# A change to a kernel

A Trainium2 kernel in Tile. Each change is traced through the code before it is run; then its result is given, and at the end why.

## The inputs

From the reference program:

~~~python
D_MODEL = 2048
BATCH = 1
SEQ = 256
DEPTH = 1
N_META = 16
BLOCK_Q = 128
D_MIX = D_MODEL
D_ATTN = D_MIX // 2
D_CONV = D_MIX - D_ATTN
ATTN_HEAD_DIM = 128
N_ATTN_HEADS = D_ATTN // ATTN_HEAD_DIM
CONV_GROUP_DIM = 128
N_CONV_GROUPS = D_CONV // CONV_GROUP_DIM
GROUP_DIM = 128
N_GROUPS = D_MIX // GROUP_DIM
CONV_WIDTH = 3
D_FF = -(-8 * D_MODEL // (3 * 256)) * 256
D_IN = 3 * D_ATTN + 3 * D_CONV + N_ATTN_HEADS
EPS = 1e-6
NEG = -1e30
GRID_W = 64
CTX_LEN = 256
MLA_HEADS = 8
MLA_NOPE = 128
MLA_ROPE = 64
MLA_V = 128
MLA_Q_RANK = 512
MLA_KV_RANK = 512
MLA_SCALE = (MLA_NOPE + MLA_ROPE) ** -0.5
ROPE_BASE = 10000.0
NA_HEADS = 4
NA_HEAD_DIM = 128
NA_KH = 8
NA_KW = 16
NA_SCALE = NA_HEAD_DIM ** -0.5
FN_GROUPS = 4
FN_CH = 128
MLA_WIDTH = MLA_HEADS * MLA_V
NA_WIDTH = NA_HEADS * NA_HEAD_DIM
FN_WIDTH = FN_GROUPS * FN_CH
MIX_WIDTH = MLA_WIDTH + NA_WIDTH + FN_WIDTH
IN_SPLITS = (MLA_Q_RANK, MLA_KV_RANK, MLA_ROPE, NA_WIDTH, NA_WIDTH, NA_WIDTH, FN_WIDTH)
def setup_inputs(seed=0):
    out = dict(first_inputs(seed))
    for name, value in second_inputs(seed + 1).items():
        if name != "x":
            out[name + "_2"] = value
    return out
def setup_inputs(seed=0):
    import zlib
    import numpy as np
    out = dict(_drawn_inputs(seed))
    spreads = {}
    factors = {'out_gain': 3.505,
     'norm_ffn': 4.808,
     'final_norm': 2.731,
     'g_attn_2': 8.0,
     'g_ffn_2': 4.315,
     'g_q_2': 8.0,
     'g_kv_2': 8.0,
     'na_rpb_2': 8.0,
     'conv_b_2': 4.97,
     'g_final_2': 2.781}
    for name, (base, spread) in spreads.items():
        noise = np.random.default_rng([zlib.crc32(name.encode()), seed]).standard_normal(out[name].shape)
        drawn = base * np.exp(spread * noise) if base else spread * noise
        out[name] = __import__('jax').numpy.asarray(drawn.astype(out[name].dtype))
    for name, factor in factors.items():
        out[name] = (out[name] * factor).astype(out[name].dtype)
    return out
~~~

## The kernel

This version passes the check below. Parts that the changes do not touch are left out, as marked.

~~~python
from contextlib import ExitStack
import numpy as np
import concourse.bacc as bacc
import concourse.bass as bass
import concourse.tile as tile
from concourse import mybir
from concourse.bass_utils import run_bass_kernel_spmd
F32 = mybir.dt.float32
F32R = mybir.dt.float32r
AF = mybir.ActivationFunctionType
ALU = mybir.AluOpType
AX = mybir.AxisListType
P = 128
D = 2048
KT = 16
S = 256
NM = 16
TX = S + NM
FF = 44
EPS = 1e-6
NEG = -1e30
NAS = 128 ** -0.5
MLAS = 192 ** -0.5
THIRDS = [(0, 16), (16, 30), (30, 44)]
MOD_PER_NS = 0.27e-3
LN_EXP = "natural_log_exp_and_others"
U = 8
BUFS = {
    "m0": 1, "m1": 1, "m2": 1, "m3": 1, "m4": 1, "m5": 1, "n4": 3, "s2a": 2, "s2b": 2, "s1a": 2, "s1b": 2,
    "s1c": 5, "gr": 2, "gv": 1, "gt": 1, "kr": 1, "nm": 2, "ll": 2, "mx": 2, "ca": 1, "cb": 1, "cc": 1,
}
PHASES = {"w1": 130, "w2": 264, "w3": 122, "w4": 264}
COLS = {}
def _cols():
    o = 0
    for name, n in (
        ("norm_mix", 16), ("out_gain", 16), ("norm_ffn", 16), ("final_norm", 16), ("g_attn", 16),
        ("g_ffn", 16), ("g_final", 16), ("g_q", 4), ("g_kv", 4), ("conv_w", 24), ("conv_w_2", 264),
        ("conv_b_2", 88), ("b_mod", 96), ("b_f", 1),
    ):
        COLS[name] = o
        o += n
    return o
NCOLS = _cols()
class Meter:
    def __init__(self, engine, cost):
        self.engine, self.cost, self.t = engine, cost, 0.0
    def __getattr__(self, name):
        f = getattr(self.engine, name)
        def call(*args, **kw):
            self.t += self.cost(name, args, kw)
            return f(*args, **kw)
        return call
def _free(ap):
    n = 1
    for x in ap.shape[1:]:
        n *= x
    return n
def _dve_cost(name, args, kw):
    out = args[0] if args else kw["out"]
    if name == "memset":
        return 0.0
    n = _free(args[1]) if name == "tensor_reduce" else _free(out)
    return 65 + n / (1.92 if name == "tensor_scalar" else 0.96)
def _pe_cost(name, args, kw):
    rhs = kw.get("rhs", args[1] if len(args) > 1 else None)
    n = _free(rhs)
    if name == "transpose":
        return 110.0
    if rhs.dtype == F32R:
        return 213.0 if n < 256 else 2 + n / 2.4
    return 8 + 4 * n / 2.4
class Stream:
    RAW = 4
    BUFS = 4
    LOOK = 3
    def __init__(self, nc, vector, ctx, tc, drams, hook):
# ... lines 78 to 80 left out
        self.raw_pool = ctx.enter_context(tc.tile_pool(name="wraw", bufs=self.RAW))
        self.w_pool = ctx.enter_context(tc.tile_pool(name="wsplit", bufs=self.BUFS))
# ... lines 83 to 87 left out
        self.raw = {}
        self.units = {}
    def load(self, n):
        while self.loaded < min(n, len(self.drams)):
            name, c = self.drams[self.loaded]
            t = self.raw_pool.tile([P, U, P], F32, tag="raw", name="raw")
            self.nc.sync.dma_start(out=t, in_=self.dr[name][c])
            self.raw[self.loaded] = t
            self.loaded += 1
    def prep(self, u):
        while self.prepped <= min(u, len(self.drams) - 1):
            v = self.prepped
            self.load(v + 1)
            src = self.raw.pop(v)
            wh = self.w_pool.tile([P, U, P], F32R, tag="wh", name="wh")
            wl = self.w_pool.tile([P, U, P], F32R, tag="wl", name="wl")
            self.nc.scalar.copy(wh, src)
            self.vector.tensor_tensor(wl, src, wh.bitcast(F32), op=ALU.subtract)
            self.units[v] = (wh, wl)
            self.units.pop(v - self.BUFS, None)
            self.load(v + 1 + self.RAW)
            self.prepped += 1
            self.hook()
    def take(self, key, look=None):
        u, i = divmod(self.pos, U)
        self.order[self.drams[u][0]].append(key)
        self.prep(u + (self.LOOK if look is None else look))
        self.pos += 1
        wh, wl = self.units[u]
        return wh, wl, i
    def pad(self):
        while self.pos % U:
            self.order[self.drams[self.pos // U][0]].append(None)
            self.pos += 1
def body(tc, d, ctx):
    nc = tc.nc
    V, A, T, G = Meter(nc.vector, _dve_cost), nc.scalar, Meter(nc.tensor, _pe_cost), nc.gpsimd
    const = ctx.enter_context(tc.tile_pool(name="const", bufs=1))
    big = ctx.enter_context(tc.tile_pool(name="big", bufs=1))
    scr = ctx.enter_context(tc.tile_pool(name="scr", bufs=1))
    pp = ctx.enter_context(tc.tile_pool(name="pp", bufs=3, space=bass.MemoryType.PSUM))
    ps2 = ctx.enter_context(tc.tile_pool(name="ps2", bufs=2, space=bass.MemoryType.PSUM))
    ps1 = ctx.enter_context(tc.tile_pool(name="ps1", bufs=1, space=bass.MemoryType.PSUM))
    tasks = []
    def tick():
        for g in list(tasks):
            try:
                next(g)
            except StopIteration:
                tasks.remove(g)
    def go(g):
        if next(g, tasks) is not tasks:
            tasks.append(g)
    def drain_until(act, k):
        while k not in act.done:
            tick()
    def drain():
        while tasks:
            tick()
    def pj():
        return pp.tile([P, 512], F32, tag="pj", name="pj")
    def st(shape, tag, dt=F32):
        return scr.tile(shape, dt, tag=tag, name=tag, bufs=BUFS[tag])
    MODW = 1024
# ... lines 152 to 156 left out
    modx = const.tile([P, 2, 96], F32, name="modx")
    modc = const.tile([P, 2, 32], F32, name="modc")
# ... lines 159 to 173 left out
    def mod_load():
        i = mod["i"]
        while mod["ld"] < min(i + 3, len(mod_list)) and mod_list[mod["ld"]][:2] == mod_list[i][:2]:
            mod_load_one()
# ... lines 178 to 203 left out
    def mod_one():
        next(mod["gen"], None)
    def hook():
        tick()
        V.t = max(V.t, T.t - 3000)
        if mod["on"] and mod["i"] < len(mod_list):
            while V.t + 1000 < T.t and mod["i"] < len(mod_list) and mod["n"] < (T.t - mod["t0"]) * MOD_PER_NS:
                t = V.t
                mod_one()
                if V.t == t:
                    break
                mod["n"] += 1
    ws = Stream(nc, V, ctx, tc, d, hook)
    cols = const.tile([P, NCOLS], F32, name="cols")
    A.preload_act_table_set(LN_EXP)
    nc.sync.dma_start(out=cols, in_=d["cols"])
    resid = const.tile([P, KT, TX], F32, name="resid")
    xr = resid[:, :, NM:TX]
    for g in range(4):
        nc.sync.dma_start(out=resid[:, 4 * g:4 * g + 4, :], in_=d["xT"][:, 4 * g:4 * g + 4, :])
        ws.load(g + 1)
    ident = const.tile([P, P], F32, name="ident")
    nc.sync.dma_start(out=ident, in_=d["ident"])
    ones = const.tile([P, P], F32, name="ones")
    V.memset(ones, 1.0)
    def col(name, i, n=1):
        o = COLS[name] + i
        return cols[:, o:o + n]
    class Act:
        def __init__(self, parts):
            self.parts = parts
            self.t = []
            self.done = set()
            for tl, n in parts:
                self.t += [(tl, i) for i in range(n)]
        def h(self, k, a=None, b=None):
            tl, i = self.t[k]
            return tl[:, i, 0, a:b]
        def l(self, k, a=None, b=None):
            tl, i = self.t[k]
            return tl[:, i, 1, a:b]
    def slots_a(n):
        return Act([
            (big.tile([P, 8, 2, n], F32R, tag="A1", name="A1"), 8),
            (big.tile([P, 4, 2, n], F32R, tag="A2a", name="A2a"), 4),
            (big.tile([P, 4, 2, n], F32R, tag="A2b", name="A2b"), 4),
        ])
    def slots_b(n):
        return Act([
            (big.tile([P, 8, 2, n], F32R, tag="B1", name="B1"), 8),
            (big.tile([P, 8, 2, n], F32R, tag="B2", name="B2"), 8),
        ])
    def split_from(act, k, src):
        h = act.h(k)
        A.copy(h, src)
        V.tensor_tensor(act.l(k), src, h.bitcast(F32), op=ALU.subtract)
        act.done.add(k)
    def mm3(out, tk, act, k, a, b, start, stop):
        wh, wl, i = tk
        assert k in act.done
        T.matmul(out, lhsT=wh[:, i, :], rhs=act.h(k, a, b), start=start, stop=False)
        T.matmul(out, lhsT=wh[:, i, :], rhs=act.l(k, a, b), start=False, stop=False)
        T.matmul(out, lhsT=wl[:, i, :], rhs=act.h(k, a, b), start=False, stop=stop)
    def proj(keys, act, ks, a, b, mid=None):
        pss = [pj() if i < 3 else ps2.tile([P, 512], F32, tag="S", name="S") for i in range(len(keys))]
        for n, k in enumerate(ks):
            for (w, c), ps in zip(keys, pss):
                mm3(ps[:, :b - a], ws.take((w, k, c)), act, k, a, b, n == 0, n == len(ks) - 1)
            if mid is not None:
                mid(n)
        return pss
    def proj_nat(w, act, nk, toks, c0, look=None, taken=None):
        pss = [pj() for _ in toks]
        for k in range(nk):
            if taken is None:
                tk = [ws.take((w, k, c0 + c)) for c in range(4)]
            else:
                tk = taken[k]
            wh, wl, i = tk[0]
            assert i % 4 == 0
            for t, ps in zip(toks, pss):
                xh, xl = act.h(k, P * t, P * t + P), act.l(k, P * t, P * t + P)
                T.matmul(ps, lhsT=xh, rhs=wh[:, i:i + 4, :], start=k == 0, stop=False)
                T.matmul(ps, lhsT=xh, rhs=wl[:, i:i + 4, :], start=False, stop=False)
                T.matmul(ps, lhsT=xl, rhs=wh[:, i:i + 4, :], start=False, stop=k == nk - 1)
        return pss
    def po(shape=(P, 512)):
        return ps1.tile(list(shape), F32, tag="po", name="po")
    def rsqrt(v, out):
        t = st([P, v.shape[-1]], "gt")
        A.activation(out, v, AF.Ln)
        A.activation(out, out, AF.Exp, scale=-0.5)
        A.activation(t, out, AF.Square)
        V.scalar_tensor_tensor(out=t, in0=t, scalar=-0.5, in1=v, op0=ALU.mult, op1=ALU.mult)
        V.scalar_tensor_tensor(out=out, in0=t, scalar=1.5, in1=out, op0=ALU.add, op1=ALU.mult)
    def rstd_of(ps, n, out):
        v = st([P, out.shape[-1]], "gv")
        V.tensor_scalar(v, ps, 1.0 / n, EPS, op0=ALU.mult, op1=ALU.add)
        rsqrt(v, out)
    h1 = slots_b(TX)
    acc = const.tile([P, 512], F32, name="acc")
    accs = st([P, TX], "s2b")
    def x_prep(k):
        g = col("norm_mix", k)
        h = h1.h(k)
        A.activation(h, resid[:, k, :], AF.Copy, scale=g)
        V.scalar_tensor_tensor(
            out=h1.l(k), in0=resid[:, k, :], scalar=g, in1=h.bitcast(F32), op0=ALU.mult, op1=ALU.subtract
        )
        h1.done.add(k)
        x = resid[:, k, :]
        if k == 0:
            G.tensor_tensor(acc[:, :TX], x, x, op=ALU.mult)
        elif k < 10:
            sq = st([P, TX], "s1c")
            G.tensor_tensor(sq, x, x, op=ALU.mult)
            G.tensor_tensor(acc[:, :TX], acc[:, :TX], sq, op=ALU.add)
        elif k == 10:
            A.activation(accs, x, AF.Square)
        else:
            sq = st([P, TX], "s1b")
            A.activation(sq, x, AF.Square)
            V.tensor_tensor(accs, accs, sq, op=ALU.add)
    rstds = st([P, 2, TX], "kr")
    rstd, rstd_sq = rstds[:, 0, :], rstds[:, 1, :]
    def x_stat():
        ps = po()
        T.matmul(ps[:, :TX], lhsT=ones, rhs=accs, start=True, stop=False)
        T.matmul(ps[:, :TX], lhsT=ones, rhs=acc[:, :TX], start=False, stop=True)
        rstd_of(ps[:, :TX], D, rstd)
        A.activation(rstd_sq, rstd, AF.Square)
    for k in range(KT):
        x_prep(k)
        if k in (0, 2, 5):
            ws.prep(ws.prepped)
    masks = st([P, 144 + TX], "cc")
    nc.sync.dma_start(out=masks, in_=d["masks"])
    mask0, mask1 = masks[:, 0:144], masks[:, 144:]
    sel = st([8, 8 * P], "ca")
    nc.sync.dma_start(out=sel, in_=d["sel"])
    csums = st([8, 2, 256 + TX], "cb")
    csum = [csums[:, 0, :], csums[:, 1, :]]
    V.memset(csums[:, :, 0:256], 0.0)
    y1 = slots_a(S)
    ALLK = list(range(KT))
    cs_box = {}
    def f_evac(ps):
        ft = st([8, 3, TX], "n4")
        fw = st([8, 2, TX], "n4")
        z, t, s = (ft[:, i, :] for i in range(3))
        w, q = fw[:, 0, :], fw[:, 1, :]
        V.tensor_tensor(z, ps[0:8, :TX], rstd[0:8, :], op=ALU.mult)
        V.tensor_scalar(z, z, col("b_f", 0)[0:8], None, op0=ALU.add)
        yield
        A.activation(t, z, AF.Abs)
        A.activation(t, t, AF.Tanh, scale=0.5)
        A.preload_act_table_set(LN_EXP)
        yield
        V.tensor_scalar(s, t, 3.0, None, op0=ALU.add)
        V.reciprocal(s, s)
        V.tensor_scalar(t, t, -1.0, 1.0, op0=ALU.mult, op1=ALU.add)
        V.tensor_tensor(s, s, t, op=ALU.mult)
        V.tensor_tensor(w, s, s, op=ALU.mult)
# ... lines 367 to 370 left out
        V.scalar_tensor_tensor(out=q, in0=q, scalar=1.0, in1=s, op0=ALU.add, op1=ALU.mult)
        V.tensor_scalar(z, z, 0.0, None, op0=ALU.min)
# ... lines 373 to 384 left out
    def gnorm(z, sq, j):
        yield
        yield
        yield
        ps = po()
        T.matmul(ps[:, :S], lhsT=ones, rhs=sq, start=True, stop=True)
        r = st([P, S], "gr")
        rstd_of(ps[:, :S], P, r)
        yield
        V.scalar_tensor_tensor(out=z, in0=z, scalar=col("out_gain", j), in1=r, op0=ALU.mult, op1=ALU.mult)
        split_from(y1, j, z)
    def attn1(h, q, hd):
        while "t" not in cs_box:
            yield
        for _ in range(4 if h == 0 else 2):
# ... lines 400 to 403 left out
        for i, n in ((0, 144), (1, TX)):
            ps = ps2.tile([P, 512], F32, tag="S", name="S")
# ... lines 406 to 408 left out
        tv = po()
        T.transpose(tv[:, 0:128], vt[:, 16:144], ident)
        T.transpose(tv[:, 128:256], vt[:, 144:272], ident)
        T.transpose(tv[0:16, 256:384], vt[:, 0:16], ident)
        vn = st([P, 384], "s2a")
        prob = []
        nm = st([P, 2], "nm")
        l = st([P, 2], "ll")
        for i, n in ((0, 144), (1, TX)):
            p = hd[:, 3 * TX:3 * TX + n] if i == 0 else hd[:, 2 * TX:3 * TX]
            V.tensor_tensor_reduce(
                p, sc[i][:, :n], mask0 if i == 0 else mask1, -1.0, -NEG * 10, ALU.add, ALU.min, nm[:, i:i + 1]
            )
            prob.append(p)
        A.copy(vn[:, 0:256], tv[:, 0:256])
        A.copy(vn[0:16, 256:384], tv[0:16, 256:384])
        for i, n in ((0, 144), (1, TX)):
            A.activation(
                prob[i], prob[i], AF.Exp, bias=nm[:, i:i + 1], scale=-1.0, accum_out=l[:, i:i + 1]
            )
        V.reciprocal(l, l)
# ... lines 430 to 433 left out
        t0 = ps2.tile([P, 512], F32, tag="T", name="T0")
        t1 = ps2.tile([P, 512], F32, tag="T", name="T1")
        T.transpose(t0[:, 0:128], prob[0][:, 16:144], ident)
        T.transpose(t0[:, 128:256], prob[1][:, 16:144], ident)
        T.transpose(t0[:, 256:384], prob[1][:, 144:272], ident)
        T.transpose(t1[0:16, 0:128], prob[0][:, 0:16], ident)
        T.transpose(t1[0:16, 128:256], prob[1][:, 0:16], ident)
        ptm = st([P, 512 + 128], "s2b")
        pt, pm = ptm[:, 0:384], ptm[0:16, 384:640]
        A.copy(pt, t0[:, :384])
        V.tensor_copy(pm, t1[0:16, :256])
        yield
        ps = po()
        T.matmul(ps[:, :S], lhsT=vn[:, 0:128], rhs=pt[:, 0:256], start=True, stop=False)
        T.matmul(ps[:, :S], lhsT=vn[0:16, 256:384], rhs=pm, start=False, stop=False)
        T.matmul(ps[:, 128:256], lhsT=vn[:, 128:256], rhs=pt[:, 256:384], start=False, stop=True)
        o = st([P, S], "s1b")
        sq = st([P, S], "s1c")
        A.copy(o, ps[:, :S])
        A.activation(sq, ps[:, :S], AF.Square)
        yield from gnorm(o, sq, h)
    def q_evac(ps):
        q = st([P, S], "s1a")
        V.scalar_tensor_tensor(out=q, in0=ps[:, :S], scalar=NAS, in1=rstd[:, NM:], op0=ALU.mult, op1=ALU.mult)
        return q
    def kv_evac(ps, t):
        V.tensor_tensor(t, ps[:, :TX], rstd, op=ALU.mult)
    def head_tile():
        return st([P, 4 * TX], "n4")
    def first_group():
        pss = [pj() for _ in range(3)]
        keys = [("w_in_f", 0), ("w_in", 0), ("w_in", 8)]
        rng = [(0, TX), (NM, TX), (0, TX)]
        for k in ALLK:
            for (w, c), (a, b), ps in zip(keys, rng, pss):
                mm3(ps[:, :b - a], ws.take((w, k, c)), h1, k, a, b, k == 0, k == KT - 1)
            if k == 13:
                x_stat()
        return pss
    pf, pq, pk = first_group()
    q = q_evac(pq)
    hd = head_tile()
    kv_evac(pk, hd[:, 0:TX])
    go(f_evac(pf))
    mod["on"] = True
    mod["t0"] = T.t
    for h in range(8):
        if h > 0:
            q = q_evac(proj([("w_in", h)], h1, ALLK, NM, TX)[0])
            hd = head_tile()
            kv_evac(proj([("w_in", 8 + h)], h1, ALLK, 0, TX)[0], hd[:, 0:TX])
        kv_evac(proj([("w_in", 16 + h)], h1, ALLK, 0, TX)[0], hd[:, TX:2 * TX])
        go(attn1(h, q, hd))
    def conv_mix(ps, gc, u, y, box, j):
        V.tensor_tensor(u, ps[:, :258], gc, op=ALU.mult)
        V.tensor_tensor(u, u, rstd_sq[:, 14:TX], op=ALU.mult)
        yield
        A.activation(y, u[:, 2:258], AF.Copy, scale=col("conv_w", 16 + j))
        yield
        V.scalar_tensor_tensor(out=y, in0=u[:, 1:257], scalar=col("conv_w", 8 + j), in1=y, op0=ALU.mult, op1=ALU.add)
        V.scalar_tensor_tensor(out=y, in0=u[:, 0:256], scalar=col("conv_w", j), in1=y, op0=ALU.mult, op1=ALU.add)
        V.tensor_tensor(y, y, rstd[:, NM:], op=ALU.mult)
        box.append(y)
    def conv_out(ps, box, j):
        while not box:
            yield
        y = box[0]
        z = st([P, S], "s1b")
        sq = st([P, S], "s1c")
        V.tensor_tensor(z, ps[:, :S], y, op=ALU.mult)
        yield
        A.activation(sq, z, AF.Square)
        yield from gnorm(z, sq, 8 + j)
    for j in range(8):
        ps = proj([("w_in", 32 + j)], h1, ALLK, 14, TX)[0]
        cv = st([P, 3, TX], "n4")
        gc, u, y = cv[:, 0, :258], cv[:, 1, :258], cv[:, 2, :S]
        A.copy(gc, ps[:, :258])
        box = []
        go(conv_mix(proj([("w_in", 40 + j)], h1, ALLK, 14, TX)[0], gc, u, y, box, j))
        go(conv_out(proj([("w_in", 24 + j)], h1, ALLK, NM, TX)[0], box, j))
    ws.pad()
    hf = slots_b(S)
    def acc_add(sq, first):
        if first:
            V.tensor_copy(acc[:, :S], sq)
        else:
            V.tensor_tensor(acc[:, :S], acc[:, :S], sq, op=ALU.add)
    def out1_evac(ps, j):
# ... lines 523 to 525 left out
        h = hf.h(j)
        sq = st([P, S], "s1c")
        A.activation(h, xr[:, j, :], AF.Copy, scale=g)
        A.activation(sq, xr[:, j, :], AF.Square)
        yield
        V.scalar_tensor_tensor(
            out=hf.l(j), in0=xr[:, j, :], scalar=g, in1=h.bitcast(F32), op0=ALU.mult, op1=ALU.subtract
        )
        hf.done.add(j)
        acc_add(sq, j == 0)
    def groups_first(n, first):
        yield list(range(first))
        for j in range(first, n):
            yield [j]
    mod["on"] = False
    for js in groups_first(KT, 5):
        mod["on"] = len(js) == 1
        mid = (lambda n: drain() if n == 14 else None) if len(js) > 1 else None
        pss = proj([("w_out", j) for j in js], y1, ALLK, 0, S, mid)
        for j, ps in zip(js, pss):
            go(out1_evac(ps, j))
    ws.pad()
    rf = st([P, S], "kr")
    def ffn1_stat():
        ps = po()
        T.matmul(ps[:, :S], lhsT=ones, rhs=acc[:, :S], start=True, stop=True)
        rstd_of(ps[:, :S], D, rf)
    def g_evac(ps, g):
        t = g["t"] = st([P, S], "s1b")
        V.tensor_tensor(t, ps[:, :S], rf, op=ALU.mult)
        yield
        A.activation(t, t, AF.Silu)
        yield
        V.tensor_tensor(t, t, rf, op=ALU.mult)
        g["done"] = True
    def u_evac(ps, g, act, i):
        while "done" not in g:
            yield
        g = g["t"]
        V.tensor_tensor(g, ps[:, :S], g, op=ALU.mult)
        yield
        h = act.h(i)
        A.copy(h, g)
        yield
        V.tensor_tensor(act.l(i), g, h.bitcast(F32), op=ALU.subtract)
        act.done.add(i)
    mod["ln"] = False
    act = slots_a(S)
    acc2 = acc
    def down1_evac(ps, j, last):
        V.tensor_tensor(xr[:, j, :], xr[:, j, :], ps[:, :S], op=ALU.add)
        if last:
            yield
            sq = st([P, 512], "s2a")
            A.activation(sq[:, 0:S], xr[:, j, :], AF.Square)
            A.activation(sq[:, S:], xr[:, j, :], AF.Square, scale=col("final_norm", j))
            yield
            if j == 0:
                V.tensor_copy(acc2, sq)
            else:
                V.tensor_tensor(acc2, acc2, sq, op=ALU.add)
    ctx_state = {}
    def mod_finish_a():
        for t, n in ((modx, 96), (modc, 32)):
            V.tensor_tensor(t[:, 0, 0:32], t[:, 0, 0:32], t[:, 1, 0:32], op=ALU.add)
            V.tensor_tensor(t[:, 0, 0:32], t[:, 0, 0:32], col("b_mod", 0, 32), op=ALU.add)
            V.scalar_tensor_tensor(
                out=t[:, 1, 0:16], in0=t[:, 0, 16:32], scalar=1.0, in1=col("g_attn", 0, 16),
                op0=ALU.add, op1=ALU.mult,
            )
    def mod_finish_b():
        V.tensor_tensor(modx[:, 0, 32:96], modx[:, 0, 32:96], modx[:, 1, 32:96], op=ALU.add)
        V.tensor_tensor(modx[:, 0, 32:96], modx[:, 0, 32:96], col("b_mod", 32, 64), op=ALU.add)
        V.scalar_tensor_tensor(
            out=modx[:, 1, 64:80], in0=modx[:, 0, 64:80], scalar=1.0, in1=col("g_ffn", 0, 16),
            op0=ALU.add, op1=ALU.mult,
        )
    def norm_group(src, r, gt, go_, sht, sho, dst, g):
        t = st([P, 4, S], "n4")
        rb = r.unsqueeze(1).to_broadcast([P, 4, S])
        V.tensor_tensor(t, src, rb, op=ALU.mult)
        yield
        for i in range(4):
            k = 4 * g + i
            A.activation(
                t[:, i, :], t[:, i, :], AF.Identity,
                scale=gt[:, go_ + k:go_ + k + 1], bias=sht[:, sho + k:sho + k + 1],
            )
            A.copy(dst.h(k), t[:, i, :])
# ... lines 615 to 619 left out
    def ctx_prep():
        mod_finish_a()
        ca = st([P, 4, S], "n4")
        for g in range(4):
            t = st([P, 4, S], "n4") if g else ca
            G.dma_start(out=t, in_=d["ctxT"][:, 4 * g:4 * g + 4, :])
            A.activation(t, t, AF.Square)
            if g:
                V.tensor_tensor(ca, ca, t, op=ALU.add)
            yield
        V.tensor_tensor(ca[:, 0:2, :], ca[:, 0:2, :], ca[:, 2:4, :], op=ALU.add)
        V.tensor_tensor(ca[:, 0, :], ca[:, 0, :], ca[:, 1, :], op=ALU.add)
        yield
        ps = po()
        T.matmul(ps[:, :S], lhsT=ones, rhs=ca[:, 0, :], start=True, stop=True)
        rc = st([P, S], "gr")
        rstd_of(ps[:, :S], D, rc)
        yield
        ch = slots_b(S)
        ctx_state["h"] = ch
        for g in range(4):
            t = st([P, 4, S], "n4")
            G.dma_start(out=t, in_=d["ctxT"][:, 4 * g:4 * g + 4, :])
            yield
            yield from norm_group(t, rc, modc[:, 1, :], 0, modc[:, 0, :], 0, ch, g)
    first = True
    for ti, (f0, f1) in enumerate(THIRDS):
        act.done.clear()
        lst = [(w, f) for f in range(f0, f1) for w in ("w_gate", "w_up")]
        g = None
        i = 0
        while i < len(lst):
            n = 5 if first else 1
            mid = (lambda n: ffn1_stat() if n == 8 else None) if first else None
            first = False
            keys = lst[i:i + n]
            pss = proj(keys, hf, ALLK, 0, S, mid)
            for (w, f), ps in zip(keys, pss):
                if w == "w_gate":
                    g = {}
                    go(g_evac(ps, g))
                else:
                    go(u_evac(ps, g, act, f - f0))
                if n > 1:
                    drain()
            i += n
        last = ti == 2
        if last:
            while mod["i"] < len(mod_list):
                mod_one()
            A.preload_act_table_set(LN_EXP)
            go(ctx_prep())
        for j in range(KT):
            ps = pj()
            for k in range(f0, f1):
                if k == f1 - 1 and j == 0:
                    drain_until(act, k - f0)
                mm3(ps[:, :S], ws.take(("w_down", k, j)), act, k - f0, 0, S, k == f0, k == f1 - 1)
            go(down1_evac(ps, j, last))
    ws.pad()
    mod_finish_b()
    xh = slots_a(S)
    def x2_norm():
        for _ in range(4):
            yield
        ps = po()
        T.matmul(ps, lhsT=ones, rhs=acc2, start=True, stop=True)
        r1 = st([P, S], "gr")
        r2 = st([P, S], "gr")
        v2 = st([P, S], "s1a")
        V.tensor_copy(v2, ps[:, S:])
        rstd_of(ps[:, :S], D, r1)
        yield
        t = st([P, S], "s1a")
        V.tensor_tensor(t, r1, r1, op=ALU.mult)
        V.tensor_tensor(t, t, v2, op=ALU.mult)
        rstd_of(t, D, r2)
        yield
        for g in range(4):
            for i in range(4):
                k = 4 * g + i
                V.scalar_tensor_tensor(
                    out=xr[:, k, :], in0=xr[:, k, :], scalar=col("final_norm", k), in1=r1,
                    op0=ALU.mult, op1=ALU.mult,
                )
            yield
            yield from norm_group(xr[:, 4 * g:4 * g + 4, :], r2, modx[:, 1, :], 0, modx[:, 0, :], 0, xh, g)
            yield
    kns = [st([P, 2, 512], "m%d" % i) for i in range(2)]
    vns = [st([P, 2, 512], "m%d" % i) for i in (2, 3)]
    kr = st([P, 512], "kr")
    ckvc = st([P, 4, S], "m4")
    def kn(h):
        return kns[h // 2][:, h % 2, :]
    def vn(t):
        return vns[t // 2][:, t % 2, :]
    ch = ctx_state["h"]
    dftl = st([P, 2, 2, S], "ca")
    G.dma_start(out=dftl, in_=d["dftl"])
    cb = st([P, 4, S], "cb")
    rope, wfn = cb[:, 0:2, :], cb[:, 2:4, :].rearrange("p a (b c) -> p (a b) c", c=P)
    G.dma_start(out=rope, in_=d["rope"])
    G.dma_start(out=wfn, in_=d["w_fnet"])
    cc = st([P, 3 * P], "cc")
    perm, dftc = cc[:, 0:P], cc[:, P:]
    G.dma_start(out=perm, in_=d["perm"])
    G.dma_start(out=dftc, in_=d["dftc"])
    tasks.append(x2_norm())
    def lat_norm(src, gain):
        sq = st([P, 4, S], "n4")
        A.activation(sq, src, AF.Square)
        yield
        V.tensor_tensor(sq[:, 0:2, :], sq[:, 0:2, :], sq[:, 2:4, :], op=ALU.add)
# ... lines 733 to 735 left out
        ps = po()
# ... lines 737 to 745 left out
        ps = proj([("kn", c)], ch, ALLK, 0, S)[0]
        A.copy(kn(c)[:, S:], ps[:, :S])
    for c in range(4):
        ps = proj([("ckv", c)], ch, ALLK, 0, S)[0]
        A.copy(ckvc[:, c, :], ps[:, :S])
    ps = proj([("kr", 0)], ch, ALLK, 0, S)[0]
    A.copy(kr[:, S:], ps[:, :S])
    for t, ps in enumerate(proj_nat("vn", ch, KT, (0, 1), 0)):
        A.copy(vn(2 + t), ps)
    go(lat_norm(ckvc, "g_kv"))
    mla_in = big.tile([P, 16, S], F32, tag="B1", name="mla_in")
    qn, fx, cq, ckv = (mla_in[:, 4 * i:4 * i + 4, :] for i in range(4))
    y2b = big.tile([P, 8, 2, S], F32R, tag="B2", name="y2b")
    def y2_split(tl, i, src):
        h = tl[:, i, 0, :]
        A.copy(h, src)
        V.tensor_tensor(tl[:, i, 1, :], src, h.bitcast(F32), op=ALU.subtract)
    def softmax_tail(prob, l):
        V.reciprocal(l, l)
        for i in range(2):
            V.tensor_scalar(prob[i], prob[i], l[:, i:i + 1], None, op0=ALU.mult)
    def pv(prob, vsl, tl, i, gap=2):
        pts = []
        for half in range(2):
            tp = ps2.tile([P, 512], F32, tag="T", name="T0")
# ... lines 771 to 782 left out
        for _ in range(gap):
            yield
        ps = po()
# ... lines 786 to 791 left out
    def na_head(h):
# ... lines 793 to 796 left out
        nm = st([P, 2], "nm")
        l = st([P, 2], "ll")
        prob = []
        for qi in range(2):
            ps = ps2.tile([P, 512], F32, tag="S", name="S")
# ... lines 802 to 810 left out
    def fourier(g):
        x = fx[:, g, :]
        ps = ps2.tile([P, 512], F32, tag="S", name="S")
# ... lines 814 to 818 left out
        ps = pj()
# ... lines 820 to 829 left out
        ps = ps2.tile([P, 512], F32, tag="T", name="T0")
        T.matmul(ps[:, :S], lhsT=wfn[:, g, :], rhs=sp, start=True, stop=True)
        y2_split(y2b, 4 + g, ps[:, :S])
    def seq(*gens):
        for g in gens:
            yield from g
            yield
    for c in range(4):
        ps = proj([("qn", c)], xh, ALLK, 0, S)[0]
        A.activation(qn[:, c, :], ps[:, :S], AF.Copy, scale=NAS)
    for c in range(4):
        ps = proj([("kn", c)], xh, ALLK, 0, S)[0]
        A.copy(kn(c)[:, :S], ps[:, :S])
    for t, ps in enumerate(proj_nat("vn", xh, KT, (0, 1), 0)):
# ... lines 844 to 846 left out
        ps = proj([("ckv", c)], xh, ALLK, 0, S)[0]
# ... lines 848 to 850 left out
        ps = proj([("cq", c)], xh, ALLK, 0, S)[0]
        A.copy(cq[:, c, :], ps[:, :S])
    go(lat_norm(cq, "g_q"))
    def rope_apply(dst, raw):
        ps = po()
        T.matmul(ps[:, :S], lhsT=perm, rhs=raw, start=True, stop=True)
        t = st([P, S], "s1c")
        V.tensor_tensor(t, ps[:, :S], rope[:, 1, :], op=ALU.mult)
        V.tensor_tensor(dst, raw, rope[:, 0, :], op=ALU.mult)
        V.tensor_tensor(dst, dst, t, op=ALU.add)
    ps = proj([("kr", 0)], xh, ALLK, 0, S)[0]
    A.copy(kr[:, :S], ps[:, :S])
    for c in range(4):
        ps = proj([("fx", c)], xh, ALLK, 0, S)[0]
# ... lines 865 to 869 left out
    ckvt = big.tile([P, 4, 2, 512], F32R, tag="A1", name="ckvn")
    cqt = big.tile([P, 4, 2, S], F32R, tag="A2a", name="cqn")
# ... lines 872 to 874 left out
    def half_split(tl, i, a, src):
        h = tl[:, i, 0, a:a + S]
        A.copy(h, src)
        V.tensor_tensor(tl[:, i, 1, a:a + S], src, h.bitcast(F32), op=ALU.subtract)
# ... lines 879 to 890 left out
        for _ in g:
            pass
    vm = [None, None]
    def v_half(g):
        tk = [[ws.take(("uv", k, 4 * g + c), look=2 if k > 1 else None) for c in range(4)] for k in range(4)]
        if g == 0:
            t0 = big.tile([P, 4, 512], F32, tag="A2b", name="vm0")
# ... lines 898 to 910 left out
    def tick_slow():
        for g in list(slow):
            if next(g, slow) is slow:
                slow.remove(g)
    def mla_head(h, q, qr, k):
        e = 64 * (h % 2)
        pr = st([P, 2, 512], "n4")
        mx = st([P, 2], "mx")
        nm = st([P, 2], "nm")
        l = st([P, 2], "ll")
        prob = []
        for qi in range(2):
            ps = ps2.tile([P, 512], F32, tag="S", name="S")
# ... lines 924 to 934 left out
    KQ = list(range(4))
    y2a_box["t"] = big.tile([P, 8, 2, S], F32R, tag="B1", name="y2a")
    qr = None
    v_half(0)
    for h in range(8):
# ... lines 940 to 945 left out
        ps = proj([("uqn", h)], cqn, KQ, 0, S)[0]
        q = st([P, S], "s1a")
        A.copy(q, ps[:, :S])
        ps = proj([("uk", h)], ckvn, KQ, 0, 512)[0]
        k_ = st([P, 512], "s2a")
        V.tensor_copy(k_, ps)
        if h % 2 == 0:
            rope_apply(qr, qr)
        tick_slow()
        slow.append(mla_head(h, q, qr, k_))
    ws.pad()
    y2 = Act([(y2a_box["t"], 8), (y2b, 8)])
    y2.done |= set(range(16))
    K2 = list(range(8, 16)) + list(range(8))
    hf2 = slots_a(S + 2)
    def out2_evac(ps, j):
        V.scalar_tensor_tensor(
            out=xr[:, j, :], in0=ps[:, :S], scalar=modx[:, 0, 32 + j:33 + j], in1=xr[:, j, :],
            op0=ALU.mult, op1=ALU.add,
        )
        yield
        sq = st([P, S], "s1c")
        g = modx[:, 1, 64 + j:65 + j]
        h = hf2.h(j, 0, S)
        A.activation(h, xr[:, j, :], AF.Copy, scale=g)
        A.activation(sq, xr[:, j, :], AF.Square)
        yield
        V.scalar_tensor_tensor(
            out=hf2.l(j, 0, S), in0=xr[:, j, :], scalar=g, in1=h.bitcast(F32), op0=ALU.mult, op1=ALU.subtract
        )
        hf2.done.add(j)
        acc_add(sq, j == 0)
    def shift_cols():
        for (tl, n), k0 in zip(hf2.parts, (0, 8, 12)):
            sh = modx[:, 0, 48 + k0:48 + k0 + n].unsqueeze(2).to_broadcast([P, n, 2])
            A.copy(tl[:, :, 0, S:S + 2], sh)
            V.tensor_tensor(tl[:, :, 1, S:S + 2], sh, tl[:, :, 0, S:S + 2].bitcast(F32), op=ALU.subtract)
    def out2_mid(n):
        if n in (1, 5, 9):
            tick_slow()
        if n == 9:
            assert not slow
    for js in groups_first(KT, 3):
        pss = proj([("w_out2", j) for j in js], y2, K2, 0, S, out2_mid if len(js) > 1 else None)
        if len(js) > 1:
            shift_cols()
        for j, ps in zip(js, pss):
            go(out2_evac(ps, j))
    ws.pad()
    rf2 = st([P, S], "gr")
    def ffn2_stat():
        ps = po()
        T.matmul(ps[:, :S], lhsT=ones, rhs=acc[:, :S], start=True, stop=True)
        rstd_of(ps[:, :S], D, rf2)
    act2 = slots_b(S)
    def conv_evac(ps, c, box):
        u = st([P, S], "s1c")
        s1 = st([P, 1], "nm")
        y = st([P, S], "s1b" if c < FF else "s1a")
        w = [col("conv_w_2", 88 * j + c) for j in range(3)]
        V.tensor_tensor(u, ps[:, :S], rf2, op=ALU.mult)
        A.copy(s1, ps[:, S:S + 1])
        yield
        A.activation(u, u, AF.Identity, bias=s1)
        A.activation(y, u, AF.Identity, scale=w[1], bias=col("conv_b_2", c))
        yield
        V.scalar_tensor_tensor(
            out=y[:, 1:], in0=u[:, 0:S - 1], scalar=w[0], in1=y[:, 1:], op0=ALU.mult, op1=ALU.add
        )
        V.scalar_tensor_tensor(
            out=y[:, :S - 1], in0=u[:, 1:S], scalar=w[2], in1=y[:, :S - 1], op0=ALU.mult, op1=ALU.add
        )
        yield
        if c < FF:
            A.activation(y, y, AF.Silu)
            box["g"] = y
            return
        V.tensor_tensor(y, y, box["g"], op=ALU.mult)
        yield
        i = box["i"]
        h = act2.h(i)
        A.copy(h, y)
        yield
        V.tensor_tensor(act2.l(i), y, h.bitcast(F32), op=ALU.subtract)
        act2.done.add(i)
    first = True
    for ti, (f0, f1) in enumerate(THIRDS):
        act2.done.clear()
        lst = [c for f in range(f0, f1) for c in (f, FF + f)]
        i = 0
        while i < len(lst):
            n = 5 if first else 1
            mid = (lambda n: ffn2_stat() if n == 8 else None) if first else None
            keys = [("w_up2", c) for c in lst[i:i + n]]
            pss = proj(keys, hf2, ALLK, 0, S + 2, mid)
            for (_, c), ps in zip(keys, pss):
                if c < FF:
                    box = {"i": c - f0}
                go(conv_evac(ps, c, box))
                if first:
                    drain()
            first = False
            i += n
        last = ti == 2
        for j in range(KT):
            ps = pj()
            for k in range(f0, f1):
                if k == f1 - 1 and j == 0:
                    drain_until(act2, k - f0)
                mm3(ps[:, :S], ws.take(("w_down2", k, j)), act2, k - f0, 0, S, k == f0, k == f1 - 1)
            V.scalar_tensor_tensor(
                out=xr[:, j, :], in0=ps[:, :S], scalar=modx[:, 0, 80 + j:81 + j], in1=xr[:, j, :],
                op0=ALU.mult, op1=ALU.add,
            )
            if last:
                if j == 0:
                    A.preload_act_table_set(LN_EXP)
                sq = st([P, S], "s1c")
                A.activation(sq, xr[:, j, :], AF.Square)
                acc_add(sq, j == 0)
                A.activation(xr[:, j, :], xr[:, j, :], AF.Copy, scale=col("g_final", j))
    ws.pad()
    ps = po()
    T.matmul(ps[:, :S], lhsT=ones, rhs=acc[:, :S], start=True, stop=True)
    r = st([P, S], "gr")
    rstd_of(ps[:, :S], D, r)
    for g in range(4):
        o = st([P, 4, S], "n4")
        V.tensor_tensor(o, xr[:, 4 * g:4 * g + 4, :], r.unsqueeze(1).to_broadcast([P, 4, S]), op=ALU.mult)
        nc.sync.dma_start(out=d["out"][:, 4 * g:4 * g + 4, :], in_=o)
    assert ws.pos == U * len(ws.drams)
    return ws.order
SHAPES = {
    "cols": [P, NCOLS], "xT": [P, KT, TX], "ctxT": [P, KT, S], "ident": [P, P], "masks": [P, 144 + TX],
    "sel": [8, 8 * P], "w_mod": [2, 96, P, 1024], "c_bc": [2, P, 1024],
    "cc_bc": [2, P, 1024], "perm": [P, P], "rope": [P, 2, S], "dftc": [P, 2 * P], "dftl": [P, 2, 2, S],
    "w_fnet": [P, 4, P], "na_bias": [4, P, 2, 512],
}
SHAPES.update({n: [c, P, U, P] for n, c in PHASES.items()})
def build():
    nc = bacc.Bacc("TRN2", target_bir_lowering=False, num_devices=1)
    d = {n: nc.dram_tensor(n, s, F32, kind="ExternalInput").ap() for n, s in SHAPES.items()}
    d["out"] = nc.dram_tensor("out", [P, KT, S], F32, kind="ExternalOutput").ap()
    with tile.TileContext(nc) as tc, ExitStack() as ctx:
        with tc.manual_schedule():
            order = body(tc, d, ctx)
    nc.finalize()
    return nc, order
def _colform(a):
    return np.ascontiguousarray(np.asarray(a).reshape(-1, P).T)
def _constants():
    c = {"ident": np.eye(P, dtype=np.float32)}
    qi = np.arange(P)
    m0 = np.zeros((P, 144), np.float32)
    m0[np.arange(144)[None, :] > qi[:, None] + NM] = NEG
    m1 = np.zeros((P, TX), np.float32)
    m1[np.arange(TX)[None, :] > qi[:, None] + NM + P] = NEG
    c["masks"] = np.concatenate([m0, m1], axis=1)
    sel = np.zeros((8, 8, P), np.float32)
    for h in range(8):
        sel[h, h] = -1.0
    c["sel"] = sel.reshape(8, 8 * P)
    perm = np.zeros((P, P), np.float32)
    for i in range(P):
        perm[i ^ 16, i] = 1.0
    c["perm"] = perm
    freqs = np.float32(10000.0) ** (-np.arange(16, dtype=np.float32) / np.float32(16))
    pos = np.arange(S)
    ang = np.zeros((64, S), np.float32)
    sgn = np.zeros((64, 1), np.float32)
    for i in range(64):
        p = pos // 64 if i < 32 else pos % 64
        ang[i] = p.astype(np.float32) * freqs[i % 16]
        sgn[i] = -1.0 if i % 32 < 16 else 1.0
    rp = np.stack([np.cos(ang), np.sin(ang) * sgn], axis=1).astype(np.float32)
    c["rope"] = np.concatenate([rp, rp], axis=0)
    k = np.arange(P)
    a = 2 * np.pi * (np.outer(k, k) % P) / P
    c["dftc"] = np.concatenate([np.cos(a), np.sin(a)], axis=1).astype(np.float32)
    t = np.arange(S)
    a = 2 * np.pi * (np.outer(t, t) % S) / S
    sc = 1.0 / np.sqrt(float(S * P))
    dl = np.stack([np.cos(a) * sc, -np.sin(a) * sc], axis=1)
    c["dftl"] = np.ascontiguousarray(dl.reshape(2, P, 2, S).transpose(1, 0, 2, 3)).astype(np.float32)
    return c
def _na_bias(rpb):
    q = np.arange(S)
    r, w = q // 64, q % 64
    start = np.clip(w - 8, 0, 64 - 16)
    inside = (w[None, :] >= start[:, None]) & (w[None, :] < start[:, None] + 16)
    rr = r[None, :] - r[:, None] + 7
    rc = np.where(inside, w[None, :] - w[:, None] + 15, 0)
    b = np.zeros((4, S, 512), np.float32)
    b[:, :, :S] = np.where(inside[None], rpb[:, rr, rc], np.float32(NEG))
    return np.ascontiguousarray(b.reshape(4, 2, P, 512).transpose(0, 2, 1, 3))
def kernel(
    x, meta, norm_mix, w_in, b_f, conv_w, out_gain, w_out, norm_ffn, w_gate, w_up, w_down,
    final_norm, c_2, ctx_2, c_ctx_2, w_mod_2, b_mod_2, g_attn_2, g_ffn_2, w_in_2, g_q_2, w_uq_2,
    g_kv_2, w_ukv_2, na_rpb_2, w_fnet_2, w_out_2, w_up_2, conv_w_2, conv_b_2, w_down_2,
    g_final_2,
):
    nc, order = build()
    n = lambda a: np.asarray(a)
    ins = _constants()
    cols = np.zeros((P, NCOLS), np.float32)
    for name, a in (
        ("norm_mix", norm_mix), ("out_gain", out_gain), ("norm_ffn", norm_ffn), ("final_norm", final_norm),
        ("g_attn", g_attn_2), ("g_ffn", g_ffn_2), ("g_final", g_final_2), ("g_q", g_q_2), ("g_kv", g_kv_2),
        ("conv_w", conv_w), ("conv_w_2", conv_w_2), ("conv_b_2", conv_b_2), ("b_mod", b_mod_2),
    ):
# ... lines 1156 to 1164 left out
    for nm, a in (("c_bc", c_2), ("cc_bc", c_ctx_2)):
# ... lines 1166 to 1196 left out
~~~

## The check

Each version is built for the chip and then run in the instruction-level simulator with its race detector on. The run must end, and the outputs must be finite and agree with the reference within bounds. A version can fail by a data race, a semaphore race, a deadlock, NaN or inf, wrong values, a read of memory that it has not written, or a refusal by the build. The simulator fills memory that was never written with NaN and refuses most reads of bytes that still belong to an earlier tile. Tile gives a tile its slot at its first write; tiles of one tag take their slots in the order in which the code first writes them, while other ready work may be reordered; a deadlock over slots is found when the kernel is built. The race detector takes semaphore waits and drains, with what follows from them, as order. Queue order serves between TensorE's matmuls and transposes, except in the row-tile case below; on another engine it does not order a compute instruction's write after an earlier compute instruction's read, whatever the distance. It also counts as data races, when nothing orders them, two engines on one PSUM bank and 32-partition quadrant, reads included; two matmuls from different row tiles of one tiling mode into one bank and quadrant; and two Pool instructions in which different Q7 cores both read or both write the same 16 partitions, the cores being counted from each operand's start partition. A wait on an engine's compute instruction covers its earlier compute instructions. Most reads of SBUF or PSUM bytes last written under another tensor's name are refused, padding included.

## Change 1, to the kernel above

~~~diff
--- before.py
+++ after.py
@@ -26,7 +26,7 @@
 LN_EXP = "natural_log_exp_and_others"
 U = 8
 BUFS = {
-    "m0": 1, "m1": 1, "m2": 1, "m3": 1, "m4": 1, "m5": 1, "n4": 3, "s2a": 2, "s2b": 2, "s1a": 2, "s1b": 2,
+    "m0": 1, "m1": 1, "m2": 1, "m3": 1, "m4": 1, "m5": 1, "n4": 3, "s2a": 2, "s2b": 2, "s1a": 2, "s1b": 3,
     "s1c": 5, "gr": 2, "gv": 1, "gt": 1, "kr": 1, "nm": 2, "ll": 2, "mx": 2, "ca": 1, "cb": 1, "cc": 1,
 }
 PHASES = {"w1": 130, "w2": 264, "w3": 122, "w4": 264}
@@ -272,6 +272,13 @@
             if mid is not None:
                 mid(n)
         return pss
+    def down(w, js, act, f0, f1):
+        pss = [pj() for _ in js]
+        for k in range(f0, f1):
+            drain_until(act, k - f0)
+            for j, ps in zip(js, pss):
+                mm3(ps[:, :S], ws.take((w, k, j)), act, k - f0, 0, S, k == f0, k == f1 - 1)
+        return pss
     def proj_nat(w, act, nk, toks, c0, look=None, taken=None):
         pss = [pj() for _ in toks]
         for k in range(nk):
@@ -459,7 +466,7 @@
     def kv_evac(ps, t):
         V.tensor_tensor(t, ps[:, :TX], rstd, op=ALU.mult)
     def head_tile():
-        return st([P, 4 * TX], "n4")
+        return st([P, 3 * TX + 144], "n4")
     def first_group():
         pss = [pj() for _ in range(3)]
         keys = [("w_in_f", 0), ("w_in", 0), ("w_in", 8)]
@@ -660,8 +667,6 @@
                     go(g_evac(ps, g))
                 else:
                     go(u_evac(ps, g, act, f - f0))
-                if n > 1:
-                    drain()
             i += n
         last = ti == 2
         if last:
@@ -669,13 +674,9 @@
                 mod_one()
             A.preload_act_table_set(LN_EXP)
             go(ctx_prep())
-        for j in range(KT):
-            ps = pj()
-            for k in range(f0, f1):
-                if k == f1 - 1 and j == 0:
-                    drain_until(act, k - f0)
-                mm3(ps[:, :S], ws.take(("w_down", k, j)), act, k - f0, 0, S, k == f0, k == f1 - 1)
-            go(down1_evac(ps, j, last))
+        for js in groups_first(KT, 3):
+            for j, ps in zip(js, down("w_down", js, act, f0, f1)):
+                go(down1_evac(ps, j, last))
     ws.pad()
     mod_finish_b()
     xh = slots_a(S)
@@ -998,6 +999,20 @@
         T.matmul(ps[:, :S], lhsT=ones, rhs=acc[:, :S], start=True, stop=True)
         rstd_of(ps[:, :S], D, rf2)
     act2 = slots_b(S)
+    def down2_evac(ps, j, last):
+        V.scalar_tensor_tensor(
+            out=xr[:, j, :], in0=ps[:, :S], scalar=modx[:, 0, 80 + j:81 + j], in1=xr[:, j, :],
+            op0=ALU.mult, op1=ALU.add,
+        )
+        if last:
+            if j == 0:
+                A.preload_act_table_set(LN_EXP)
+            yield
+            sq = st([P, S], "s1c")
+            A.activation(sq, xr[:, j, :], AF.Square)
+            A.activation(xr[:, j, :], xr[:, j, :], AF.Copy, scale=col("g_final", j))
+            yield
+            acc_add(sq, j == 0)
     def conv_evac(ps, c, box):
         u = st([P, S], "s1c")
         s1 = st([P, 1], "nm")
@@ -1042,28 +1057,13 @@
                 if c < FF:
                     box = {"i": c - f0}
                 go(conv_evac(ps, c, box))
-                if first:
-                    drain()
             first = False
             i += n
         last = ti == 2
-        for j in range(KT):
-            ps = pj()
-            for k in range(f0, f1):
-                if k == f1 - 1 and j == 0:
-                    drain_until(act2, k - f0)
-                mm3(ps[:, :S], ws.take(("w_down2", k, j)), act2, k - f0, 0, S, k == f0, k == f1 - 1)
-            V.scalar_tensor_tensor(
-                out=xr[:, j, :], in0=ps[:, :S], scalar=modx[:, 0, 80 + j:81 + j], in1=xr[:, j, :],
-                op0=ALU.mult, op1=ALU.add,
-            )
-            if last:
-                if j == 0:
-                    A.preload_act_table_set(LN_EXP)
-                sq = st([P, S], "s1c")
-                A.activation(sq, xr[:, j, :], AF.Square)
-                acc_add(sq, j == 0)
-                A.activation(xr[:, j, :], xr[:, j, :], AF.Copy, scale=col("g_final", j))
+        for js in groups_first(KT, 3):
+            for j, ps in zip(js, down("w_down2", js, act2, f0, f1)):
+                go(down2_evac(ps, j, last))
+    drain()
     ws.pad()
     ps = po()
     T.matmul(ps[:, :S], lhsT=ones, rhs=acc[:, :S], start=True, stop=True)
~~~

### Trace

1. Hunks in order.
   - `"s1b": 3`: the s1b tag gets a third slot.
   - `down(...)`: new helper. It allocates `len(js)` pj banks, loops k outside and j inside, and calls `drain_until(act, k - f0)` at every k.
   - `head_tile`: the free size goes from 1088 to 960 fp32, tag n4.
   - ffn1: the `drain()` after each evacuation of the first five is removed.
   - w_down: the j loop becomes `groups_first(KT, 3)` with `down`. Three `down1_evac` start together, touching pj banks, xr, s2a and acc2.
   - `down2_evac`: new generator over xr, s1c and acc, with a table preload.
   - ffn2: `if first: drain()` is removed, which touches s1c, nm, s1b and s1a.
   - w_down2: grouped the same way, with `drain()` before the final `ws.pad()`.

2. Space. The largest n4 request was 4*272 = 1088 fp32 and is now `[P, 4, S]` = 1024. Three slots give back 3*256 = 768 bytes. The s1b tag gains one slot of at most 272 fp32, 1088 bytes. Net growth is about 320 bytes per partition. The total cannot be formed with parts left out, and the growth is small.

3. Does `attn1` stay inside the shorter head tile? The last printed index is `hd[:, 3 * TX:3 * TX + n]` with n = 144, ending at 816 + 144 = 960. That is exactly the new width. The other printed slice ends at 816. Lines 400 to 403 and 406 to 408 are left out. No printed access leaves the tile.

4. ffn1 first group without drains. The keys are gate0, up0, gate1, up1, gate2, in pj, pj, pj, S, S. `go(g_evac)` takes an s1b tile at once, so t0, t1 and t2 are live, which is three slots for three tiles. `u_evac` yields while `"done" not in g`.
   - The group is 80 takes, so the next proj (up2) starts at pos 80. A new unit is prepared every 8 takes, each with one `hook()` and one tick.
   - Tick 1 (pos 80): Silu for t0, t1, t2.
   - Tick 2 (pos 88): `g["done"] = True`, and the up readers multiply from ps1 and ps3.
   - Tick 3 (pos 96): `A.copy(h, g)`. Tick 4 (pos 104): the subtract.

5. Does a PSUM bank come back too late there? up2 reuses the first pj bank, read at `go`. gate3's first matmul comes after tick 3, and it can take the bank of ps2, read at `go`; ps1 is read in tick 2. The gate3 evacuation takes a fourth s1b tile after tick 4, when t0's subtract has been traced. The third slot is enough, and no ring blocks here.

6. `down` in the first two thirds. For js = [0, 1, 2], three pj tiles are first written at k = f0. The previous three pj users (up, gate, up) have been read: the last `u_evac` finds done set after the two ticks of its proj and multiplies at `go`. At k = 15, `drain_until(act, 15)` ticks twice and finishes the copy and subtract. With `last` False, `down1_evac` ends after its V add. Every k is in `act.done` before the next `act.done.clear()`. Nothing is left hanging.

7. The last third, f0 = 30, f1 = 44, `last` True. After the group of three, this runs with no tick between:
   `for j, ps in zip(js, down("w_down", js, act, f0, f1)): go(down1_evac(ps, j, last))`.
   Each of d0, d1 and d2 does its `V.tensor_tensor(xr...)` and yields. Next in each come `sq = st([P, 512], "s2a")`, two A squares and another `yield`. Only then does V read sq into acc2. `"s2a"` has 2 slots. Are three tiles live at once?

8. Follow the ticks. For j = 3, `down` takes 14 tiles. Its `drain_until` calls find everything done, so only `hook()` ticks.
   - Tick A: d0 writes sq in slot 0, d1 writes sq in slot 1, and d2's `A.activation(sq[:, 0:S], ...)` is the first write of a third s2a tile. It must have slot 0 released.
   - Slot 0's last reader is d0's `V.tensor_copy(acc2, sq)`, issued only in tick B.
   - Before tick B, `prep` issues `self.nc.scalar.copy(wh, src)` on ScalarE, behind d2's blocked square, then `self.vector.tensor_tensor(wl, src, wh.bitcast(F32), ...)` on VectorE, which needs that wh. The hook comes after both.

9. Can VectorE reach d0's copy regardless? The Trainium skill states that the ScalarE and VectorE queues are strict FIFO. The VectorE queue holds the wl subtract ahead of `V.tensor_copy(acc2, sq)`. The subtract waits for the wh copy, the wh copy sits behind d2's square, and the square waits for slot 0, which waits for `V.tensor_copy`. The cycle is closed. The kernel is written under `tc.manual_schedule()`, so the code's order is the order of each queue.

10. Does anything break that cycle? An extra tick between A and B with no prep would not help: tick A itself already puts d2's square before any V read of d0's sq. V's read would then need to precede the wl subtract, and no `drain()` or `drain_until` tick lies between. One unit gives one tick, and the mod list is already exhausted by `while mod["i"] < len(mod_list): mod_one()`. Units remain to prepare, since w3 and w4 follow. In the old code one evacuation started per 14 takes, so at most two such tiles overlapped.

11. ffn2 first group, the second removed drain. Five `conv_evac` start in a row. Each first step takes `s1 = st([P, 1], "nm")`, written by `A.copy(s1, ps[:, S:S + 1])`, and then yields. Tag nm has 2 slots. The third copy needs the first s1 released, whose reader is `A.activation(u, u, AF.Identity, bias=s1)`, placed after a yield and so later in the same ScalarE queue. ScalarE would wait for its own later instruction. This is a second cycle, with no other engine needed.

12. `down2_evac`. Three s1c tiles against 5 slots are enough. The acc adds keep the order j = 0, 1, 2, because tasks advance in list order. `drain()` completes the last ones before the final `ones` matmul. xr is scaled by g_final after its square, as before. No value fault shows.

13. Weighing. The numbers and banks appear right, and s1b was widened for the new overlap. The s2a ring (2 slots, three tiles) and the nm ring (2 slots, five tiles) were not. Both cycles follow from the written order and depend on no timing. The s2a cycle, in the last third of w_down, comes first, and the nm one follows in ffn2. The forecast is a deadlock over slots, most likely reported while the kernel is built.

Verdict before the run: it deadlocks (chance of passing: 3 in 100).

### Result

The version deadlocked.

~~~text
DeadlockException: Deadlock detected!
Tile s2a_13516 (needed by I-13517, InstActivation from kernel.py::587) is waiting for a slot of tag 's2a' (without tag= or offset=, a tile's tag is its name) of pool 'scr' (bufs=2); all of that tag's slots are held by s2a_13510, s2a_13513.
Tile raw_13549 (needed by I-13550, InstDMACopy from kernel.py::94) is waiting for a slot of tag 'raw' (without tag= or offset=, a tile's tag is its name) of pool 'wraw' (bufs=4); all of that tag's slots are held by raw_13395, raw_13427, raw_13468, raw_13506.
If the tiles on a line above must be live at the same time, raise bufs= for their tag or give some of them another tag.
  line 1147, in kernel: nc, order = build()
  line 1089, in build: with tile.TileContext(nc) as tc, ExitStack() as ctx:
~~~

## Trying a fix

Steps 7 to 9 found it: `s2a_13516` is d2's square tile, held out by d0's `s2a_13510` and d1's `s2a_13513`; `raw_13549` waits behind the same stall. The patch mends this, step 11's nm ring, and s1a, where up0 and up1 outlive up2's first write.

~~~diff
--- before.py
+++ after.py
@@ -587,5 +587,4 @@
             A.activation(sq[:, 0:S], xr[:, j, :], AF.Square)
             A.activation(sq[:, S:], xr[:, j, :], AF.Square, scale=col("final_norm", j))
-            yield
             if j == 0:
                 V.tensor_copy(acc2, sq)
@@ -1015,7 +1014,7 @@
             acc_add(sq, j == 0)
     def conv_evac(ps, c, box):
-        u = st([P, S], "s1c")
-        s1 = st([P, 1], "nm")
-        y = st([P, S], "s1b" if c < FF else "s1a")
+        us = st([P, S + 1], "s1c")
+        u, s1 = us[:, :S], us[:, S:S + 1]
+        y = st([P, S], "s1b" if c < FF else ("s1a", "s2a")[c % 2])
         w = [col("conv_w_2", 88 * j + c) for j in range(3)]
         V.tensor_tensor(u, ps[:, :S], rf2, op=ALU.mult)
~~~

Without the second yield, d0's read of its s2a tile is queued before d2's square, so two slots suffice. In ffn2 the bias column rides in the s1c tile, 257 of 272 columns, and five tiles meet five slots. The up tiles alternate between s1a and s2a, which has no other printed user there. No space is added. The risk left is a further ring on unprinted lines, or a hidden value fault. Chance of passing: 85 in 100.

The patched version passed the check.

The pass confirms that the patch cures the fault: d0's and d1's s2a reads are now queued before d2's square, and the groups of three stay. It gives up the tick between squares and sums. The us and s1a/s2a hunks were not run alone, so the nm and s1a cycles are traced, not proven. The patched version was not run on a chip. Groups of two in the last third of w_down would also mend the s2a ring by the trace, but that was not run, and it leaves the two rings of ffn2 as they are.

## Why change 1 failed

A tile takes its slot at its first write, and a tag's ring must free a slot without waiting for work queued behind that write. The rule comes from the code and the message. The earlier kernel started one evacuation per 14 takes, at least one tick apart, so the read that freed a slot was written before the square that needed it.

On a chip. The build stops while the instructions are being ordered, so no program exists and nothing reaches a chip.

The trace in hindsight. The forecast was right; steps 7 to 9 decided it.

Step 6 is false in "`drain_until(act, 15)` ticks twice": 45 takes precede k = 15, so six unit starts have already ticked, and the first two finish the copy and subtract.

Step 10 is false in "with no prep would not help": the cycle of step 9 runs through that prep's `wh` copy. Whether `norm_group` would close another is left out.

Step 3 covers the printed slices alone; the patched version keeps the same head tile and passed. Step 9's reading of `manual_schedule()` is a guess that the result bears out.

Step 11's second cycle follows from the code, but no run showed it. Step 13 misses a third ring, s1a: up2's `y` is first written two ticks before up0's subtract frees a slot.

To carry over. When a change groups generators that used to start one at a time, or removes a drain between them, count the first writes of each scratch tag against its `bufs`, in one tick and over the ticks that each tile lives. Then check whether the read that frees a slot stands behind work that waits for the blocked write.
